# A change to a kernel

A Trainium2 kernel in raw Bass. Each change is traced through the code before it is run; then its result is given, and at the end why.

## The inputs

From the reference program:

~~~python
D_MODEL = 1024
BATCH = 1
SEQ = 512
DEPTH = 2
D_MIX = D_MODEL
NSA_HEADS = 6
NSA_KV_HEADS = 2
NSA_HPG = NSA_HEADS // NSA_KV_HEADS
NSA_DH = 64
NSA_CMP_LEN = 32
NSA_CMP_STRIDE = 16
NSA_SLC_LEN = 64
NSA_TOPN = 16
NSA_WINDOW = 512
NSA_Q_BLOCK = 64
NSA_FORCE = 1.0e4
MLA_HEADS = 6
MLA_Q_LORA = 256
MLA_KV_LORA = 128
MLA_NOPE = 64
MLA_ROPE = 32
MLA_VDIM = 64
MLA_Q_BLOCK = 128
ROPE_THETA = 10000.0
POOL_WINDOWS = (2, 4, 8, 16)
POOL_GROUP = 64
POOL_WIDTH = 4 * POOL_GROUP
D_FF = 4 * D_MODEL
EPS = 1e-6
NSA_Q_W = NSA_HEADS * NSA_DH
NSA_KV_W = 3 * 2 * NSA_KV_HEADS * NSA_DH
NSA_GATE_W = 3 * NSA_HEADS
IN_SPLITS = (NSA_Q_W, NSA_KV_W, NSA_GATE_W, MLA_Q_LORA, MLA_KV_LORA, MLA_ROPE, POOL_WIDTH)
P_IN = 384 + 768 + 18 + 256 + 128 + 32 + 256
kernel_name = 'hybrid_nsa_mla_pool_trunk'
_drawn_inputs = setup_inputs
def setup_inputs(seed: int = 0) -> dict:
    key = jax.random.key(seed)
    ks = jax.random.split(key, 20)
    f32 = jnp.float32
    def nrm(k, shape, s):
        return jax.random.normal(k, shape, f32) * s
    x = jax.random.normal(ks[0], (BATCH, SEQ, D_MODEL), f32)
    positions = (jnp.arange(SEQ, dtype=jnp.int32)[None, :]
                 + jax.random.randint(ks[1], (BATCH, 1), 0, 1024, dtype=jnp.int32))
    return {
        'x': x,
        'positions': positions,
        'ln1_g': 1.0 + nrm(ks[2], (DEPTH, D_MODEL), 0.05),
        'w_in': nrm(ks[3], (DEPTH, D_MODEL, P_IN), D_MODEL ** -0.5),
        'nsa_cmp_pos': nrm(ks[4], (DEPTH, 2, NSA_CMP_LEN, NSA_DH), 0.1),
        'nsa_cmp_w1': nrm(ks[5], (DEPTH, 2, NSA_CMP_LEN, NSA_DH, NSA_DH), (NSA_CMP_LEN * NSA_DH) ** -0.5),
        'nsa_cmp_w2': nrm(ks[6], (DEPTH, 2, NSA_DH, NSA_DH), NSA_DH ** -0.5),
        'mla_q_norm': 1.0 + nrm(ks[7], (DEPTH, MLA_Q_LORA), 0.05),
        'mla_w_qup': nrm(ks[8], (DEPTH, MLA_Q_LORA, MLA_HEADS * (MLA_NOPE + MLA_ROPE)), MLA_Q_LORA ** -0.5),
        'mla_kv_norm': 1.0 + nrm(ks[9], (DEPTH, MLA_KV_LORA), 0.05),
        'mla_w_kvup': nrm(ks[10], (DEPTH, MLA_KV_LORA, MLA_HEADS * (MLA_NOPE + MLA_VDIM)), MLA_KV_LORA ** -0.5),
        'pool_w': nrm(ks[11], (DEPTH, len(POOL_WINDOWS), POOL_GROUP, POOL_GROUP), POOL_GROUP ** -0.5),
        'pool_scale': 1.0 + nrm(ks[12], (DEPTH, POOL_WIDTH), 0.1),
        'w_out': nrm(ks[13], (DEPTH, D_MIX, D_MODEL), D_MIX ** -0.5),
        'ln2_g': 1.0 + nrm(ks[14], (DEPTH, D_MODEL), 0.05),
        'w_ff1': nrm(ks[15], (DEPTH, D_MODEL, D_FF), D_MODEL ** -0.5),
        'w_ff2': nrm(ks[16], (DEPTH, D_FF, D_MODEL), D_FF ** -0.5),
        'final_g': 1.0 + nrm(ks[17], (D_MODEL,), 0.05),
    }
def setup_inputs(seed=0):
    import zlib
    import numpy as np
    out = dict(_drawn_inputs(seed))
    spreads = {}
    factors = {'mla_q_norm': 8.0, 'mla_kv_norm': 5.174}
    for name, (base, spread) in spreads.items():
        noise = np.random.default_rng([zlib.crc32(name.encode()), seed]).standard_normal(out[name].shape)
        drawn = base * np.exp(spread * noise) if base else spread * noise
        out[name] = __import__('jax').numpy.asarray(drawn.astype(out[name].dtype))
    for name, factor in factors.items():
        out[name] = (out[name] * factor).astype(out[name].dtype)
    return out
~~~

## The kernel

This version passes the check below. Parts that the changes do not touch are left out, as marked.

~~~python
from contextlib import ExitStack
import numpy as np
import concourse.bass as bass
from concourse import mybir
ALU = mybir.AluOpType
ACT = mybir.ActivationFunctionType
AX_X = mybir.AxisListType.X
F32 = mybir.dt.float32
F32R = mybir.dt.float32r
BF16 = mybir.dt.bfloat16
I32 = mybir.dt.int32
P = 128
T = 512
TT = T // P
D = 1024
KT = D // P
DEPTH = 2
EPS = 1e-6
NEG = -1.0e30
NEG_GUARD = -1.0e29
ROUND = 1.5 * 2 ** 23
TINY = float(np.finfo(np.float32).tiny)
NSA_H, NSA_G, NSA_HPG, DH = 6, 2, 3, 64
CMP_LEN, CMP_STRIDE, NB = 32, 16, 32
GATE_W = 3 * NSA_H
MLA_H, NOPE, ROPE, VD = 6, 64, 32, 64
QK = NOPE + ROPE
Q_LORA, KV_LORA = 256, 128
POOL_G = 64
D_FF = 4 * D
CHUNKS = 4
C_Q, C_KV, C_GATE, C_CQ, C_CKV, C_KR, C_POOL = 0, 384, 1152, 1170, 1426, 1554, 1586
IN_UNITS = [
# ... lines 34 to 42 left out
IN_WIDTH = [256, 256, 256, 256, 256, 256, 128, 256]
X_ACT = 3
X_PIECES = 4
U_OUT = len(IN_UNITS)
U_FF = U_OUT + 4
UNITS = U_FF + 8 * CHUNKS
JOBS = [("cq0", 0), ("cq1", 1), ("ncol", 7), ("post", 6), ("ckv", 2), ("nbc", 6), ("kr", 3),
        ("kc", 0), ("vc", 1), ("gt", 5), ("mcol", 7), ("ks", 2), ("kw", 3), ("mbq", 6), ("mbk", 7),
        ("v0", 0), ("v1", 1), ("v2", 2), ("v3", 3), ("q0", 0), ("q1", 1), ("hk", 4), ("hv", 5),
        ("q2", 2), ("u0", 3), ("u1", 0),
        ("uq0", 1), ("uq1", 2), ("k2", 4), ("w2", 5), ("uq2", 3), ("uq3", 0), ("cs0", 6), ("cs1", 7),
        ("uq4", 1), ("uq5", 2), ("kn0", 3), ("kn1", 0), ("kn2", 1),
        ("vm0", 2), ("vm1", 3), ("vm2", 0), ("vm3", 1), ("py0", 4), ("py1", 5)]
N_UNITS_ATT = 2 * NSA_H + MLA_H
PAIR_OF = {}
for _h in range(NSA_H):
    PAIR_OF[2 * _h] = PAIR_OF[2 * _h + 1] = _h // 2
for _h in range(MLA_H):
    PAIR_OF[2 * NSA_H + _h] = NSA_H // 2 + _h // 2
for _s in range(N_UNITS_ATT + 2):
    if _s < N_UNITS_ATT:
        JOBS += [(f"s{_s}a", 0), (f"s{_s}b", 1), (f"s{_s}c", 2)]
    if _s == 0:
        JOBS += [("ct0", 4), ("ct1", 5)]
    if 1 <= _s <= N_UNITS_ATT:
        JOBS += [(f"t{_s - 1}a", 3), (f"t{_s - 1}b", 4), (f"t{_s - 1}c", 5)]
    if _s >= 2 and (_s == 2 or PAIR_OF[_s - 2] != PAIR_OF[_s - 3]):
        JOBS += [(f"o{PAIR_OF[_s - 2]}", 6 + PAIR_OF[_s - 2] % 2)]
JOBS += [(f"x{m}", m % 4) for m in range(KT)]
JOBS += [("ncol2", 7), ("nbc2", 6)]
FF_JOBS = [(f"f{m}", m % 4) for m in range(KT)] + [(f"g{m}", m % 4) for m in range(KT)]
PRE_JOBS = [("par", 7)] + [(f"p{m}", m % 7) for m in range(KT)]
POST_JOBS = [("ncol3", 7)] + [(f"y{n}", n) for n in range(2 * TT)]
PAR0 = KT
PAR_L = 2 * KT + 5
G_LN2, G_NEXT, G_QN, G_KVN, G_PS = 0, KT, 2 * KT, 2 * KT + 2, 2 * KT + 3
K_ID, K_CM, K_RC, K_INVW, K_INVF, K_SIGN, K_ONE = 0, 128, 256, 288, 290, 291, 292
K_W = 293
S_TILES = [(3, 0, 0, 0), (2, 1, 0, 512), (0, 1, 384, 896), (1, 2, 0, 1024)]
S_PSUM = {i: c for i, _, c, _ in S_TILES}
S_COL = {i: c for i, _, _, c in S_TILES}
T_TILES = [(0, 0, 0, 0), (1, 1, 0, 512), (3, 1, 384, 896), (2, 2, 0, 1024)]
T_COL = {j: c for j, _, _, c in T_TILES}
PW = 1280
def bank_counts(jobs):
    return [sum(b == k for _, b in jobs) for k in range(8)]
class Psum:
    def __init__(self):
        self.pre, self.body = bank_counts(PRE_JOBS), bank_counts(JOBS)
        self.ff = bank_counts(FF_JOBS)
        self.layer = [a + CHUNKS * f for a, f in zip(self.body, self.ff)]
        self.place = {}
        for jobs, base, kind in ((PRE_JOBS, [0] * 8, "pre"), (JOBS, self.pre, "layer"),
                                 (FF_JOBS, [a + b for a, b in zip(self.pre, self.body)], "ff"),
                                 (POST_JOBS, [a + DEPTH * b for a, b in zip(self.pre, self.layer)], "post")):
            seen = list(base)
            for name, b in jobs:
                self.place[name] = (b, seen[b], kind)
                seen[b] += 1
    def bank(self, name):
        return self.place[name][0]
    def before(self, name, l=0, c=0):
        b, n, kind = self.place[name]
        if kind in ("pre", "post"):
            return n
        v = l * self.layer[b] + n
        return v + c * self.ff[b] if kind == "ff" else v
PS = Psum()
class Chain:
    def __init__(self, eng, sem, per_layer, base=0):
        self.eng, self.sem, self.per, self.base, self.n, self.l = eng, sem, per_layer, base, 0, 0
    def layer(self, l):
        self.n, self.l = 0, l
    def link(self, ins):
        ins.then_inc(self.sem, 1)
        self.n += 1
        self.eng.wait_ge(self.sem, self.l * self.per + self.base + self.n)
def build(nc, x, positions, ln1_g, w_in, nsa_cmp_pos, nsa_cmp_w1, nsa_cmp_w2, mla_q_norm, mla_w_qup,
          mla_kv_norm, mla_w_kvup, pool_w, pool_scale, w_out, ln2_g, w_ff1, w_ff2, final_g,
          consts, tri, out):
    with ExitStack() as ctx:
        top = [-(-nc.sbuf_base // 32) * 32]
        def at_(name, shape, dt, offset):
            return nc.alloc_sbuf_tensor_at(name, shape, dt, offset=offset)
        def size(shape, dt):
            return int(np.prod(shape[1:])) * (2 if dt == BF16 else 4)
        def sb(name, shape, dt=F32):
            t = at_(name, shape, dt, top[0])
            t_off[name] = top[0]
            top[0] += -(-size(shape, dt) // 32) * 32
            return t
        t_off = {}
        def sem(name):
            return ctx.enter_context(nc.semaphore(name))
        xT = sb("xT", [P, KT, T])
        XH, XL = sb("XH", [P, KT, T], F32R), sb("XL", [P, KT, T], F32R)
        BH, BL = sb("BH", [P, KT, T], F32R), sb("BL", [P, KT, T], F32R)
        raw = sb("raw", [P, 2, KT, 256])
        WH, WL = sb("WH", [P, 2, KT, 256], F32R), sb("WL", [P, 2, KT, 256], F32R)
        io = sb("io", [P, TT, D])
        PT = sb("PT", [P, 2, PW])
        rs = sb("rs", [P, T])
        sqt = sb("sqt", [P, 3, T])
# ... lines 146 to 149 left out
        KSH = sb("KSH", [P, 2, 2, T], F32R)
        VN = sb("VN", [P, TT, 256])
        gates = sb("gates", [P, TT, GATE_W])
# ... lines 153 to 156 left out
        KB = sb("KB", [P, NSA_H // 2, 2 * NB])
        vcr = sb("vcr", [P, 2, DH])
        pos2 = sb("pos2", [P, 2 * CMP_LEN])
        pw = sb("pw", [P, 2, P])
        params, gl = sb("params", [P, PAR0 + DEPTH * PAR_L]), sb("gl", [P, PAR_L])
# ... lines 162 to 165 left out
        cmx, csm = sb("cmx", [P, 4 * NSA_H]), sb("csm", [P, 4 * NSA_H])
        assert top[0] <= nc.sbuf_usable_end, (top[0], nc.sbuf_usable_end)
        def over(name, shape, dt, host, skip=0):
            return at_(name, shape, dt, t_off[host] + skip)
        QM = over("QM", [P, MLA_H, T], F32, "XH")
        KM = over("KM", [P, MLA_H, T], F32, "XL")
        wq = over("wq", [P, 2, MLA_H, P], F32, "BH")
        wkv = over("wkv", [P, 2, MLA_H, 64], F32, "BH", 6144)
        w2 = over("w2", [DH, 3, DH], F32, "BH", 9216)
        KSL = [over(f"KSL{b}", [P, 2, T], F32R, t, 6 * T * 4) for b, t in enumerate(("XH", "XL"))]
        QS = [over(f"QS{h}", [P, T], F32R, "BL", h * T * 4) for h in range(4)] +\
             [over(f"QS{h}", [P, T], F32R, "BH", (h - 2) * T * 4) for h in range(4, NSA_H)]
        kraw = over("kraw", [P, 2, T], F32, "io", 10240)
        bcmp = over("bcmp", [P, 2, 16, 2 * NB], F32, "BL")
        sc = over("sc", [P, TT, NSA_H, NB], F32, "BL", 8192)
        hx, hg = (over(n, [DH, 2, 2 * NB], F32, "BL", 11264 + 512 * k) for k, n in enumerate(["hx", "hg"]))
        pr = over("pr", [P, 2, PW], F32, "io")
        VM = over("VM", [P, TT, MLA_H * VD], F32, "io", 10240)
        pa, pb = (over(n, [P, 2, T + CMP_STRIDE], F32, "io", k * 4224) for k, n in enumerate(["pa", "pb"]))
        prs = over("prs", [2 * CMP_LEN, P], F32, "io", 9024)
        w1 = over("w1", [P, 2, 16, DH], F32, "PT")
        krz, krt = over("krz", [P, T], F32, "PTc"), over("krt", [P, T], F32, "PTc", 2048)
        relu, asq = (over(n, [P, 2, T], F32, "io", k * 4096) for k, n in enumerate(["relu", "asq"]))
        prow = over("prow", [P, P], F32, "sqt")
        trif = over("trif", [P, P], F32, "sqt", 512)
# ... lines 191 to 195 left out
        psum = ctx.enter_context(nc.psum_tensor("psum", [P, 8, 512], F32))
        def f32(ap):
            return ap.bitcast(F32)
        def rot(h):
            if h % 2:
                return up[64:96, 0, CMP_STRIDE:], up[64:96, 1, CMP_STRIDE:]
            return kcv[64:96, 0, 0:T], kcv[64:96, 1, 0:T]
# ... lines 203 to 218 left out
        kh_ready, kl_ready = sem("kh_ready"), sem("kl_ready")
        qh_ready, ql_ready = sem("qh_ready"), sem("ql_ready")
        gates_ready = sem("gates_ready")
# ... lines 222 to 224 left out
        pool_add, pooled_ready = sem("pool_add"), sem("pooled_ready")
        qrot_ready, qm_ready = sem("qrot_ready"), sem("qm_ready")
        csub_ready, cexp_ready, cp_ready = sem("csub_ready"), sem("cexp_ready"), sem("cp_ready")
        max_ready, fac_ready, p_ready = sem("max_ready"), sem("fac_ready"), sem("p_ready")
        bh_ready = sem("bh_ready")
# ... lines 230 to 234 left out
        def plain_waits(eng, *waits):
            values = [(s, eng.to_reg(v)) for s, v in waits]
            eng.wait_ge(const_loaded, 48)
            for s, v in values:
                eng.wait_ge(s, v)
        def free_before(name, l):
            return moved[PS.bank(name)], PS.before(name, l)
        def wait_full(eng, name, l=0, c=0):
            eng.wait_ge(full[PS.bank(name)], PS.before(name, l, c) + 1)
        def wait_moved(eng, name, l=0, c=0):
            eng.wait_ge(moved[PS.bank(name)], PS.before(name, l, c) + 1)
        def release(ins, name):
            ins.then_inc(moved[PS.bank(name)], 1)
        B_PL = KT + KT * CHUNKS
        B_ORDER = [6, 7, 0, 1, 2, 3, 4, 5]
        NSMALL = 15
        DVE_PRE, DVE_PL = 15, 99
        POOL_PRE, POOL_PL = 0, 5
        def split_counts(n, l, c=0):
            hi, lo = (1, 1) if n < 0 else (n + 3, n + 2)
            return (w_hi, l * HI_PL + c * 8 + hi), (w_lo, l * UNITS + c * 8 + lo)
        HI_PL = UNITS + 1
        def raw_count(n):
            return sum(len(IN_UNITS[k]) if k < U_OUT else 1 for k in range(n % 2, n + 1, 2))
        RAW_PL = [raw_count(UNITS - 2), raw_count(UNITS - 1)]
# ... lines 260 to 268 left out
            def par(row, src):
                r = src.rearrange("(r p) -> r p", p=P)
                sp.dma_start(prow[row:row + r.shape[0], :], r).then_inc(par_loaded, 16)
# ... lines 272 to 279 left out
            def load(n, l, pieces):
                plain_waits(sp, *split_counts(n - 2, l), *([(w_lo0, l + 1)] if n == 2 else []))
                col = 0
                for src, width in pieces:
                    sp.dma_start(raw[:, n % 2, :, col:col + width],
                                 src.rearrange("(k p) n -> p k n", p=P)).then_inc(raw_loaded[n % 2], 16)
                    col += width
            def load_in(n, l):
                load(n, l, [(w_in[l, :, a:a + w], w) for a, w in IN_UNITS[n]])
            def load_ff(l, c):
                for u in range(8):
                    plain_waits(sp, *split_counts(U_FF + u - 2, l, c))
                    if u < 4:
                        src = w_ff1[l, :, bass.ds(c * D + 256 * u, 256)]
                    else:
                        src = w_ff2[l, bass.ds(c * D, D), 256 * (u - 4):256 * (u - 3)]
                    sp.dma_start(raw[:, u % 2, :, :], src.rearrange("(k p) n -> p k n", p=P))\
                      .then_inc(raw_loaded[u % 2], 16)
# ... lines 298 to 331 left out
        def _(pe):
            def begin(name, l=0, c=0):
                pe.wait_ge(moved[PS.bank(name)], PS.before(name, l, c))
                return psum[:, PS.bank(name), :]
            def done(mm, name):
                mm.then_inc(full[PS.bank(name)], 1)
            def three(o, wh, wl, h, lo, first, last):
                pe.matmul(o, wh, h, start=first, stop=False)
                pe.matmul(o, wl, h, start=False, stop=False)
                return pe.matmul(o, wh, lo, start=False, stop=last)
            def unit_split(n, l, c=0):
                for s, v in split_counts(n, l, c):
                    pe.wait_ge(s, v)
            def dense(name, slot, half, l, c=0, H=XH, L=XL, tiles=None, order=range(KT), first=True, last=True):
                o = begin(name, l, c) if first else psum[:, PS.bank(name), :]
                for n, k in enumerate(order):
                    if tiles is not None:
                        tiles(k)
                    cols = slice(half * P, (half + 1) * P)
                    mm = three(o, WH[:, slot, k, cols], WL[:, slot, k, cols], H[:, k, :], L[:, k, :],
                               first and n == 0, last and n == len(order) - 1)
                if last:
                    done(mm, name)
            def columns(name, l=0):
                o = begin(name, l)
                for t in range(TT):
                    mm = pe.matmul(o[:, t:t + 1], rs[:, t * P:(t + 1) * P], ones, start=True, stop=True)
                done(mm, name)
            def spread(name, k, l=0):
                o = begin(name, l)
                done(pe.matmul(o, ones.to_broadcast([P, P]), sqt[:, k, :], start=True, stop=True), name)
# ... lines 363 to 372 left out
            def attention(l):
                def operands(u):
                    if u < 2 * NSA_H:
                        h, br = u // 2, u % 2
                        g = h // NSA_HPG
                        return QS[h], (KSH[:, br, g, :], KSL[br][:, g, :])
                    h = u - 2 * NSA_H
                    return QM[0:QK, h, :], (KM[0:QK, h, :],)
                def scores(u):
# ... lines 382 to 387 left out
                    if u == 2 * NSA_H:
                        pe.wait_ge(qm_ready, l * MLA_H + MLA_H)
                        pe.wait_ge(kr_spread, l + 1)
                        for t in range(TT):
                            wait_moved(pe, f"vm{t}", l)
                    for i, b, col, _ in S_TILES:
                        name = f"s{u}{'abc'[b]}"
# ... lines 395 to 401 left out
                def transposes(u):
                    pe.wait_ge(p_ready, l * 4 * N_UNITS_ATT + 4 * (u + 1))
                    for j, b, col, _ in T_TILES:
                        name = f"t{u}{'abc'[b]}"
                        o = begin(name, l) if col == 0 else psum[:, 3 + b, :]
                        for i in range(j, TT):
                            mm = pe.transpose(o[:, col + (i - j) * P:col + (i - j + 1) * P],
                                              pr[:, u % 2, S_COL[i] + j * P:S_COL[i] + (j + 1) * P], ident)
                        if col or b != 1:
                            done(mm, name)
                def values(u):
                    pair = PAIR_OF[u]
                    name = f"o{pair}"
                    if u == 0 or PAIR_OF[u - 1] != pair:
                        begin(name, l)
                    nsa = u < 2 * NSA_H
                    h = u // 2 if nsa else u - 2 * NSA_H
                    r = (h % 2) * 64
                    o = psum[r:r + 64, PS.bank(name), :]
                    first = (not nsa) or u % 2 == 0
                    for b in "abc":
                        wait_moved(pe, f"t{u}{b}", l)
                    if nsa and u % 2 == 0:
                        q, b = (h % 4) * NB, h // 4
                        pe.matmul(o, vcr[q:q + NB, b, :], PTc[q:q + NB, b, :], start=True, stop=False)
                        first = False
                    last = (not nsa) or u % 2 == 1
                    for j in range(TT):
                        n = T - j * P
                        if nsa:
                            g = (u % 2) * 2 + h // NSA_HPG
                            v = VN[:, j, g * DH:(g + 1) * DH]
                        else:
                            v = VM[:, j, h * VD:(h + 1) * VD]
                        mm = pe.matmul(o[:, j * P:T], v, PT[:, u % 2, T_COL[j]:T_COL[j] + n],
                                       start=first and j == 0, stop=last and j == TT - 1)
                    if u + 1 == N_UNITS_ATT or PAIR_OF[u + 1] != pair:
                        done(mm, name)
                for s in range(N_UNITS_ATT + 2):
                    if s < N_UNITS_ATT:
                        scores(s)
                    if s == 0:
                        pe.wait_ge(cp_ready, l + 1)
                        pe.wait_ge(kr_spread, l + 1)
                        for b, n in ((0, 4), (1, 2)):
# ... lines 447 to 453 left out
                        unit_split(U_OUT, l)
                        dense("x0", 0, 0, l, 0, BH, BL, lambda k: mixed(k, l), B_ORDER[:6], last=False)
                    if 1 <= s <= N_UNITS_ATT:
                        transposes(s - 1)
                    if s >= 2:
                        values(s - 2)
            def hidden(k, l, c):
                pe.wait_ge(bh_ready, l * B_PL + c * KT + (KT + k + 1))
                pe.wait_ge(bl_ready, l * (KT * CHUNKS) + c * KT + (k + 1))
            def mixed(k, l):
                pe.wait_ge(bh_ready, l * B_PL + B_ORDER.index(k) + 1)
                wait_moved(pe, f"o{k}" if k < 6 else f"py{k - 6}", l)
            def gained(k, l):
                pe.wait_ge(xh_ready, l * 2 * KT + (k + 1))
                pe.wait_ge(xl_ready, l * 2 * KT + (k + 1))
            def ff_chunk(l, c):
                for m in range(2, KT):
                    if m % 2 == 0:
                        unit_split(U_FF + m // 2, l, c)
                    dense(f"f{m}", (m // 2) % 2, m % 2, l, c)
                for m in range(KT):
                    if m % 2 == 0:
                        unit_split(U_FF + 4 + m // 2, l, c)
                    dense(f"g{m}", (m // 2) % 2, m % 2, l, c, BH, BL,
                          (lambda k: hidden(k, l, c)) if m == 0 else None)
            with pe.Fori(0, DEPTH) as l:
# ... lines 480 to 540 left out
                def up_q(h):
                    o = begin(f"uq{h}", l)
                    for k in range(2):
                        mm = pe.matmul(o, wq[:, k, h, :], cq[:, k, :], start=(k == 0), stop=(k == 1))
                    done(mm, f"uq{h}")
# ... lines 546 to 572 left out
                wait_moved(pe, "mbk", l)
                for p in range(3):
                    done(pe.matmul(begin(f"kn{p}", l), wkv[:, 0, 2 * p:2 * p + 2, :].rearrange("p h c -> p (h c)"), ckv[:], start=True, stop=True), f"kn{p}")
                for t in range(TT):
                    done(pe.matmul(begin(f"vm{t}", l)[:, 0:MLA_H * VD], ckv[:, t * P:(t + 1) * P], wkv[:, 1, :, :].rearrange("p h c -> p (h c)"),
                                   start=True, stop=True), f"vm{t}")
                pe.wait_ge(pooled_ready, l * 2 + 2)
                for k in range(2):
                    done(pe.matmul(begin(f"py{k}", l), pw[:, k, :], pb[:, k, CMP_STRIDE:], start=True, stop=True), f"py{k}")
                attention(l)
                dense("x0", 0, 0, l, 0, BH, BL, lambda k: mixed(k, l), B_ORDER[6:], first=False)
                for m in range(1, KT):
                    if m % 2 == 0:
                        unit_split(U_OUT + m // 2, l)
                    dense(f"x{m}", (m // 2) % 2, m % 2, l, 0, BH, BL)
# ... lines 588 to 614 left out
        def _(act):
            def copy(o, i, **kw):
                return act.activation(o, i, ACT.Copy, **kw)
            def split_hi(n, l, job, c=None):
                s = n % 2
                if c is None:
# ... lines 621 to 628 left out
                for a in ((0, P) if n == 0 else (0,)):
                    b = P if n == 0 and a == 0 else w
                    copy(WH[:, s, :, a:b], raw[:, s, :, a:b]).then_inc(w_hi, 1)
            def prep(m, norm, gain):
                copy(XH[:, m, :], xT[:, m, :], scale=gain).then_inc(xh_ready, 1)
                if m >= 2:
                    act.wait_ge(sq_added, norm * KT + (m - 1))
                act.activation(sqt[:, m % 2, :], xT[:, m, :], ACT.Square).then_inc(sq_ready, 1)
            act.wait_ge(trig_arg, 1)
            act.activation(sintab[:], trig[:, 1, :], ACT.Sin).then_inc(sin_ready, 1)
# ... lines 639 to 650 left out
            def ff_chunk(l, c, last):
                for m in range(KT):
                    wait_moved(act, f"f{m}", l, c)
                    act.activation(BH[:, m, :], relu[:, m % 2, :], ACT.Square).then_inc(bh_ready, 1)
                    if m % 2:
                        split_hi(U_FF + m // 2 + 2, l, (f"f{m}", l, c), c)
                for m in range(KT):
                    if last:
                        wait_moved(act, f"g{m}", l, c)
                        prep(m, l * 2 + 2, gl[:, G_NEXT + m:G_NEXT + m + 1])
                    if m % 2 and not (last and m // 2 >= 2):
                        split_hi(U_FF + 4 + m // 2 + 2, l, (f"g{m}", l, c), c)
            with act.Fori(0, DEPTH) as l:
                def queries_high(h):
                    rows = slice((h % 2) * DH, (h % 2) * DH + DH)
                    wait_moved(act, f"q{h // 2}", l)
                    copy(QS[h][rows, :], qT[rows, h // 2, :]).then_inc(qh_ready, 1)
                split_hi(0, l, None)
                split_hi(1, l, None)
# ... lines 670 to 673 left out
                for k, (src, name) in enumerate(((cq[:, 0, :], "cq0"), (cq[:, 1, :], "cq1"), (ckv[:], "ckv"))):
                    wait_moved(act, name, l)
                    act.activation(sqt[:, k, :], src, ACT.Square).then_inc(msq_ready, 1)
                split_hi(4, l, ("vc", l))
                wait_full(act, "gt", l)
# ... lines 679 to 699 left out
                def up_q(h):
                    wait_full(act, f"uq{h}", l)
                    release(copy(QM[:, h, :], psum[:, PS.bank(f"uq{h}"), :]), f"uq{h}")
# ... lines 703 to 706 left out
                act.wait_ge(csub_ready, l + 1)
                act.activation(sc[:], sc[:], ACT.Exp).then_inc(cexp_ready, 1)
                for p in range(3):
                    wait_full(act, f"kn{p}", l)
                    copy(KM[0:NOPE, 2 * p, :], psum[0:NOPE, PS.bank(f"kn{p}"), :])
                    release(copy(KM[0:NOPE, 2 * p + 1, :], psum[NOPE:P, PS.bank(f"kn{p}"), :]), f"kn{p}")
                for k in range(2):
                    wait_full(act, f"py{k}", l)
                    copy(BH[:, 6 + k, :], psum[:, PS.bank(f"py{k}"), :], scale=gl[:, G_PS + k:G_PS + k + 1])\
                        .then_inc(bh_ready, 1)
                for s in range(N_UNITS_ATT + 3):
                    if s == 2:
                        wait_full(act, "vm3", l)
                        queries_high(4)
                        queries_high(5)
                    if s == 1:
# ... lines 723 to 735 left out
                    if 1 <= s <= N_UNITS_ATT:
                        u = s - 1
                        wait_full(act, f"t{u}a", l)
                        release(copy(PT[:, u % 2, 0:512], psum[:, 3, :]), f"t{u}a")
                        wait_full(act, f"t{u}c", l)
                        release(copy(PT[:, u % 2, 1024:PW], psum[:, 5, 0:256]), f"t{u}c")
                    u = s - 3
                    if u >= 0 and (u + 1 == N_UNITS_ATT or PAIR_OF[u + 1] != PAIR_OF[u]):
                        pair = PAIR_OF[u]
                        wait_full(act, f"o{pair}", l)
                        copy(BH[:, pair, :], psum[:, PS.bank(f"o{pair}"), :]).then_inc(bh_ready, 1)
                for m in range(KT):
                    wait_moved(act, f"x{m}", l)
# ... lines 749 to 755 left out
                ff_chunk(l, CHUNKS - 1, True)
            copy(identr[:], ident).then_inc(identr_ready, 1)
            act.wait_ge(rcol_ready, 2 * DEPTH + 1)
            for t in range(TT):
                n = 2 * t
                wait_full(act, f"y{n}")
                copy(io[:, t, 0:512], psum[:, PS.bank(f"y{n}"), :], scale=rcol[:, t:t + 1]).then_inc(y_act, 1)
        @block.gpsimd
        def _(pool):
            chain = Chain(pool, pool_step, POOL_PL)
            def copy(o, i, r=slice(0, P)):
                one = ct[r, K_ONE:K_ONE + 1]
                for _ in i.shape[2:]:
                    one = one.unsqueeze(1)
                return pool.tensor_tensor(o, i, one.to_broadcast(list(i.shape)), ALU.mult)
            pool.memset(KB[:], 0.0)
            pool.memset(pw[:], 0.0).then_inc(zeros_set, 1)
            pool.memset(kcv[:, :, T:], 0.0).then_inc(w_hi, 1)
            pool.memset(up[:, :, 0:CMP_STRIDE], 0.0).then_inc(w_lo, 1)
            pool.wait_ge(const_loaded, 48)
            pool.tensor_copy(identb[:], ident).then_inc(masks_set, 1)
            pool.tensor_copy(trib[:], trif[:]).then_inc(masks_set, 1)
            def split_lo(n, l, c=None):
                pool.wait_ge(*split_counts(n, l, 0 if c is None else c)[0])
                w = IN_WIDTH[n] if n < U_OUT else 256
                s, a = n % 2, P if n == 0 else 0
                pool.tensor_tensor(WL[:, s, :, a:w], raw[:, s, :, a:w], f32(WH[:, s, :, a:w]), ALU.subtract)\
                    .then_inc(w_lo, 1)
            def add_square(m, norm):
                pool.wait_ge(sq_ready, norm * KT + (m + 1))
                if m == 0:
                    copy(rs[:], sqt[:, 0, :]).then_inc(sq_added, 1)
                else:
                    pool.wait_ge(sq_added, norm * KT + m)
                    pool.tensor_tensor(rs[:], rs[:], sqt[:, m % 2, :], ALU.add).then_inc(sq_added, 1)
            for m in range(KT):
                add_square(m, 0)
            def ff_chunk(l, c, last):
                for m in range(KT):
                    wait_moved(pool, f"f{m}", l, c)
                    pool.tensor_tensor(asq[:, m % 2, :], relu[:, m % 2, :], relu[:, m % 2, :], ALU.mult)\
                        .then_inc(asq_ready, 1)
                    if m % 2:
                        split_lo(U_FF + m // 2 + 2, l, c)
                for m in range(KT):
                    if last:
                        add_square(m, l * 2 + 2)
                    if m % 2 and not (last and m // 2 >= 2):
                        split_lo(U_FF + 4 + m // 2 + 2, l, c)
            with pool.Fori(0, DEPTH) as l:
# ... lines 806 to 808 left out
                kr = raw[:, 1, :, 192:256]
                copy(kr[:, :, 32:48], kr[:, :, 16:32]).then_inc(kr_cols, 1)
                copy(kr[:, :, 48:64], kr[:, :, 0:16]).then_inc(kr_cols, 1)
                split_lo(1, l)
                pool.wait_ge(small_loaded, (l + 1) * (16 * NSMALL))
                for g in range(2):
                    copy(wq[:, g, :, QK:QK + 16], wq[:, g, :, QK - 16:QK])
                    copy(wq[:, g, :, QK + 16:P], wq[:, g, :, NOPE:NOPE + 16]).then_inc(wq_cols, 1)
                split_lo(2, l)
                split_lo(3, l)
# ... lines 819 to 823 left out
                E = T + CMP_STRIDE
                for k in range(2):
# ... lines 826 to 828 left out
                    if k:
                        chain.link(last)
                        chain.link(pool.tensor_tensor(pa[:, k, 8:E], pb[:, k, 8:E], pb[:, k, 4:E - 4], ALU.add))
                        last = pool.tensor_tensor(pb[64:P, k, 16:E], pa[64:P, k, 16:E], pa[64:P, k, 8:E - 8], ALU.add)
                    last.then_inc(pool_add, 1)
                pool.wait_ge(pool_add, l * 2 + 2)
                split_lo(9, l)
                pool.wait_ge(*split_counts(9, l)[1])
# ... lines 837 to 839 left out
                for u in range(N_UNITS_ATT):
                    for k, (i, _, _, pc) in enumerate(S_TILES):
                        if k < 2:
                            pool.wait_ge(fac_ready, l * 2 * N_UNITS_ATT + 2 * u + k + 1)
                        n = P * (i + 1)
                        p = pr[:, u % 2, pc:pc + n]
                        pool.tensor_tensor(p, p, fac[:, u % 2, i:i + 1].to_broadcast([P, n]), ALU.mult)\
                            .then_inc(p_ready, 1)
                    if 1 <= u <= MLA_H:
                        h = u - 1
                        a, b = rot(h)
                        pool.wait_ge(p_ready, l * 4 * N_UNITS_ATT + 4 * (u + 1))
                        pool.wait_ge(qrot_ready, l * MLA_H + h + 1)
                        pool.tensor_tensor(QM[64:96, h, :], a, b, ALU.add).then_inc(qm_ready, 1)
                        pool.wait_ge(qm_ready, l * MLA_H + h + 1)
                for m in range(KT):
                    add_square(m, l * 2 + 1)
# ... lines 857 to 863 left out
        def _(dve):
            chain = Chain(dve, dve_step, DVE_PL, DVE_PRE)
            def bank(name):
                return psum[:, PS.bank(name), :]
            def low(m, gain, need):
                dve.wait_ge(xh_ready, need)
                dve.scalar_tensor_tensor(out=XL[:, m, :], in0=xT[:, m, :], scalar=gain, in1=f32(XH[:, m, :]),
                                         op0=ALU.mult, op1=ALU.subtract).then_inc(xl_ready, 1)
            def rsqrt(n, o, ready):
                a, t, y = na[:, 0:n], nt[:, 0:n], ni[:, 0:n]
                chain.link(dve.tensor_scalar(y, a.bitcast(I32), 1, None, ALU.logical_shift_right))
                chain.link(dve.tensor_scalar(y, y, -1.0, float(0x5f3759df), ALU.mult, ALU.add))
                y = y.bitcast(F32)
                for k in range(3):
                    chain.link(dve.tensor_tensor(t, y, y, ALU.mult))
                    chain.link(dve.tensor_tensor(t, t, a, ALU.mult))
                    chain.link(dve.tensor_scalar(t, t, -0.5, 1.5, ALU.mult, ALU.add))
                    if k < 2:
                        chain.link(dve.tensor_tensor(y, y, t, ALU.mult))
                dve.tensor_tensor(o, y, t, ALU.mult).then_inc(*ready)
            def residual_norm(name, norm, spread, l=0):
                wait_full(dve, name, l)
                release(dve.tensor_scalar(na[:, 0:TT], bank(name)[:, 0:TT], 1.0 / D, EPS, ALU.mult, ALU.add), name)
                wait_moved(dve, name, l)
                rsqrt(TT, rcol[:, 0:TT], (rcol_ready, 1))
                dve.wait_ge(rcol_ready, norm + 1)
                if spread:
                    for t in range(TT):
                        d = dve.tensor_scalar(sqt[:, 0, t * P:(t + 1) * P], ident, rcol[:, t:t + 1], None, ALU.mult)
                    d.then_inc(diag_ready, 1)
# ... lines 894 to 903 left out
            for r, quarter in ((r0, 0.0), (r1, 0.25)):
# ... lines 905 to 909 left out
                chain.link(dve.tensor_scalar(r, r, float(2.0 * np.pi * quarter), 3.1415925, ALU.add, ALU.min))
                dve.tensor_scalar(r, r, -3.1415925, None, ALU.max).then_inc(trig_arg, 1)
            wait_full(dve, "par")
            n = PAR0 + DEPTH * PAR_L
            release(dve.tensor_copy(params[:], bank("par")[:, 0:n]), "par")
            def moved_in(m):
                wait_full(dve, f"p{m}")
                release(dve.tensor_copy(xT[:, m, :], bank(f"p{m}")), f"p{m}")
# ... lines 918 to 943 left out
            with dve.Fori(0, DEPTH) as l:
# ... lines 945 to 955 left out
                def scaled(name, o):
                    wait_full(dve, name, l)
                    release(dve.tensor_tensor(o, bank(name), rs[:], ALU.mult), name)
                def queries(k):
                    name = f"q{k}"
                    wait_full(dve, name, l)
                    release(dve.scalar_tensor_tensor(out=qT[:, k, :], in0=bank(name), scalar=DH ** -0.5, in1=rs[:],
                                                     op0=ALU.mult, op1=ALU.mult), name)
                def queries_low(h):
                    r = (h % 2) * DH
                    dve.wait_ge(qh_ready, l * NSA_H + h + 1)
                    dve.tensor_tensor(QS[h][DH - r:2 * DH - r, :], qT[r:r + DH, h // 2, :], f32(QS[h][r:r + DH, :]),
                                      ALU.subtract).then_inc(ql_ready, 1)
# ... lines 969 to 1013 left out
                chain.link(dve.tensor_scalar(gates[:], gates[:], 1.0, None, ALU.add))
                dve.reciprocal(gates[:], gates[:]).then_inc(gates_ready, 1)
                queries(0)
                queries(1)
# ... lines 1018 to 1034 left out
                scaled("u1", up[:, 1, CMP_STRIDE:])
                def rotate(h):
                    wait_moved(dve, f"uq{h}", l)
                    if h >= 2:
                        dve.wait_ge(qm_ready, l * MLA_H + h - 1)
                    a, b = rot(h)
                    chain.link(dve.tensor_tensor(a, QM[64:96, h, :], costab[64:96, :], ALU.mult))
                    dve.tensor_tensor(b, QM[96:128, h, :], sintab[96:128, :], ALU.mult).then_inc(qrot_ready, 1)
# ... lines 1043 to 1077 left out
                for g in range(2):
                    for br in range(2):
                        if br == 0:
                            dve.wait_ge(kl_ready, l * 8 + 2 * g + 2)
                        dve.tensor_copy(KSL[br][(1 - g) * DH:(2 - g) * DH, g, :], KSL[br][g * DH:(g + 1) * DH, g, :])\
                           .then_inc(kl_ready, 1)
                dve.wait_ge(pool_add, l * 2 + 2)
                for k in range(2):
                    for half, s in ((0, pa), (1, pb)):
                        r = slice(half * 64, half * 64 + 64)
                        head, rest = slice(CMP_STRIDE, 2 * CMP_STRIDE), slice(2 * CMP_STRIDE, T + CMP_STRIDE)
                        rc = ct[r, K_RC + k * 16:K_RC + (k + 1) * 16]
                        chain.link(dve.tensor_tensor(pb[r, k, 0:CMP_STRIDE], s[r, k, head], rc, ALU.mult))
                        dve.tensor_tensor(pb[r, k, head], pb[r, k, 0:CMP_STRIDE], up[r, k, head], ALU.subtract)
                        d = dve.scalar_tensor_tensor(out=pb[r, k, rest], in0=s[r, k, rest],
                                                     scalar=ct[r, K_INVW + k:K_INVW + k + 1], in1=up[r, k, rest],
                                                     op0=ALU.mult, op1=ALU.subtract)
                    d.then_inc(pooled_ready, 1)
                dve.wait_ge(cexp_ready, l + 1)
                chain.link(dve.tensor_reduce(csm[:], scv, AX_X, ALU.add))
                chain.link(dve.tensor_scalar(csm[:], csm[:], TINY, None, ALU.max))
                chain.link(dve.reciprocal(csm[:], csm[:]))
                dve.wait_ge(gates_ready, l + 1)
                csv = csm[:].rearrange("p (t h) -> p t h", t=TT)
                chain.link(dve.tensor_tensor(csv, csv, gates[:, :, 0:GATE_W:3], ALU.mult))
                dve.tensor_tensor(scv, scv, csm[:].unsqueeze(2).to_broadcast([P, TT * NSA_H, NB]), ALU.mult)\
                   .then_inc(cp_ready, 1)
                for t in range(TT):
                    wait_full(dve, f"vm{t}", l)
                    release(dve.tensor_copy(VM[:, t, :], bank(f"vm{t}")[:, 0:MLA_H * VD]), f"vm{t}")
                for k in range(2):
                    dve.wait_ge(bh_ready, l * B_PL + k + 1)
                    release(dve.scalar_tensor_tensor(out=BL[:, 6 + k, :], in0=bank(f"py{k}"),
                                                     scalar=gl[:, G_PS + k:G_PS + k + 1], in1=f32(BH[:, 6 + k, :]),
                                                     op0=ALU.mult, op1=ALU.subtract), f"py{k}")
                def transposed(u):
                    wait_full(dve, f"t{u}b", l)
                    release(dve.tensor_copy(PT[:, u % 2, 512:1024], psum[:, 4, :]), f"t{u}b")
                for s in range(N_UNITS_ATT + 3):
                    if s < N_UNITS_ATT:
                        k = s % 2
# ... lines 1119 to 1133 left out
                    if s == 2:
                        queries_low(4)
                        queries_low(5)
                    if s == 1:
                        wait_full(dve, "ct1", l)
                        release(dve.tensor_copy(PTc[0:2 * NB, 1, :], bank("ct1")[0:2 * NB, :]), "ct1")
                    if s < N_UNITS_ATT:
                        for b, part in (("a", slice(3, 4)), ("c", slice(0, 3))):
                            wait_moved(dve, f"s{s}{b}", l)
                            d = dve.reciprocal(fac[:, k, part], ssum[:, k, part])
                            if nsa:
                                chain.link(d)
                                col = 3 * (s // 2) + 1 + s % 2
                                d = dve.tensor_tensor(fac[:, k, part], fac[:, k, part], gates[:, part, col], ALU.mult)
                            d.then_inc(fac_ready, 1)
                            if b == "a" and s:
                                transposed(s - 1)
                    if s == N_UNITS_ATT:
                        transposed(s - 1)
                    if 1 <= s <= MLA_H:
                        rotate(s - 1)
                    u = s - 3
                    if u >= 0 and (u + 1 == N_UNITS_ATT or PAIR_OF[u + 1] != PAIR_OF[u]):
                        pair = PAIR_OF[u]
                        dve.wait_ge(bh_ready, l * B_PL + 3 + pair)
                        release(dve.tensor_tensor(BL[:, pair, :], bank(f"o{pair}"), f32(BH[:, pair, :]), ALU.subtract),
                                f"o{pair}")
# ... lines 1161 to 1164 left out
                residual_norm("ncol2", l * 2 + 1, True, l)
                plain_waits(dve, (moved[PS.bank("nbc2")], PS.before("nbc2", l) + 1))
                with dve.Fori(0, CHUNKS - 1) as c:
                    ff_chunk(l, c, False)
# ... lines 1169 to 1199 left out
_INS = ["x", "positions", "ln1_g", "w_in", "nsa_cmp_pos", "nsa_cmp_w1", "nsa_cmp_w2", "mla_q_norm", "mla_w_qup",
        "mla_kv_norm", "mla_w_kvup", "pool_w", "pool_scale", "w_out", "ln2_g", "w_ff1", "w_ff2", "final_g"]
def kernel(**inputs):
    import concourse.bacc as _bacc
    from concourse.bass_utils import run_bass_kernel_spmd as _run
    nc = _bacc.Bacc("TRN2", target_bir_lowering=False, num_devices=1)
    arrays = {n: np.ascontiguousarray(inputs[n]) for n in _INS}
    arrays["consts"], arrays["tri"] = tables()
    args = [nc.dram_tensor(f"in_{n}", a.shape, mybir.dt.from_np(a.dtype), kind="ExternalInput").ap()
            for n, a in arrays.items()]
    out = nc.dram_tensor("out_0", (1, T, D), F32, kind="ExternalOutput").ap()
    build(nc, *args, out)
    r = _run(nc, [{f"in_{n}": a for n, a in arrays.items()}], core_ids=[0])
    return r.results[0]["out_0"]
~~~

## The check

Each version is built for the chip and then run in the instruction-level simulator with its race detector on. The run must end, and the outputs must be finite and agree with the reference within bounds. A version can fail by a data race, a semaphore race, a deadlock, NaN or inf, wrong values, a read of memory that it has not written, or a refusal by the build. The simulator fills memory that was never written with NaN and refuses most reads of bytes that still belong to an earlier tile. The race detector takes semaphore waits and drains, with what follows from them, as order. Queue order serves between TensorE's matmuls and transposes, except in the row-tile case below; on another engine it does not order a compute instruction's write after an earlier compute instruction's read, whatever the distance. It also counts as data races, when nothing orders them, two engines on one PSUM bank and 32-partition quadrant, reads included; two matmuls from different row tiles of one tiling mode into one bank and quadrant; and two Pool instructions in which different Q7 cores both read or both write the same 16 partitions, the cores being counted from each operand's start partition. A wait on an engine's compute instruction covers its earlier compute instructions. Most reads of SBUF or PSUM bytes last written under another tensor's name are refused, padding included.

## Change 1, to the kernel above

~~~diff
--- before.py
+++ after.py
@@ -52,7 +52,7 @@
         ("q2", 2), ("u0", 3), ("u1", 0),
         ("uq0", 1), ("uq1", 2), ("k2", 4), ("w2", 5), ("uq2", 3), ("uq3", 0), ("cs0", 6), ("cs1", 7),
         ("uq4", 1), ("uq5", 2), ("kn0", 3), ("kn1", 0), ("kn2", 1),
-        ("vm0", 2), ("vm1", 3), ("vm2", 0), ("vm3", 1), ("py0", 4), ("py1", 5)]
+        ("vm0", 2), ("vm1", 3), ("vm2", 0), ("vm3", 1)]
 N_UNITS_ATT = 2 * NSA_H + MLA_H
 PAIR_OF = {}
 for _h in range(NSA_H):
@@ -66,6 +66,8 @@
         JOBS += [("ct0", 4), ("ct1", 5)]
     if 1 <= _s <= N_UNITS_ATT:
         JOBS += [(f"t{_s - 1}a", 3), (f"t{_s - 1}b", 4), (f"t{_s - 1}c", 5)]
+    if _s in (1, 2):
+        JOBS += [(f"py{_s - 1}", 7)]
     if _s >= 2 and (_s == 2 or PAIR_OF[_s - 2] != PAIR_OF[_s - 3]):
         JOBS += [(f"o{PAIR_OF[_s - 2]}", 6 + PAIR_OF[_s - 2] % 2)]
 JOBS += [(f"x{m}", m % 4) for m in range(KT)]
@@ -175,13 +177,14 @@
         KSL = [over(f"KSL{b}", [P, 2, T], F32R, t, 6 * T * 4) for b, t in enumerate(("XH", "XL"))]
         QS = [over(f"QS{h}", [P, T], F32R, "BL", h * T * 4) for h in range(4)] +\
              [over(f"QS{h}", [P, T], F32R, "BH", (h - 2) * T * 4) for h in range(4, NSA_H)]
-        kraw = over("kraw", [P, 2, T], F32, "io", 10240)
+        kraw = over("kraw", [P, 2, T], F32, "io")
         bcmp = over("bcmp", [P, 2, 16, 2 * NB], F32, "BL")
         sc = over("sc", [P, TT, NSA_H, NB], F32, "BL", 8192)
         hx, hg = (over(n, [DH, 2, 2 * NB], F32, "BL", 11264 + 512 * k) for k, n in enumerate(["hx", "hg"]))
         pr = over("pr", [P, 2, PW], F32, "io")
         VM = over("VM", [P, TT, MLA_H * VD], F32, "io", 10240)
-        pa, pb = (over(n, [P, 2, T + CMP_STRIDE], F32, "io", k * 4224) for k, n in enumerate(["pa", "pb"]))
+        pa = over("pa", [P, 2, T + CMP_STRIDE], F32, "PT", PW * 4)
+        pb = over("pb", [P, 2, T + CMP_STRIDE], F32, "sqt")
         prs = over("prs", [2 * CMP_LEN, P], F32, "io", 9024)
         w1 = over("w1", [P, 2, 16, DH], F32, "PT")
         krz, krt = over("krz", [P, T], F32, "PTc"), over("krt", [P, T], F32, "PTc", 2048)
@@ -457,6 +460,11 @@
                         transposes(s - 1)
                     if s >= 2:
                         values(s - 2)
+                    if s in (1, 2):
+                        k = s - 1
+                        pe.wait_ge(pooled_ready, l * 2 + k + 1)
+                        done(pe.matmul(begin(f"py{k}", l), pw[:, k, :], pb[:, k, CMP_STRIDE:], start=True, stop=True),
+                             f"py{k}")
             def hidden(k, l, c):
                 pe.wait_ge(bh_ready, l * B_PL + c * KT + (KT + k + 1))
                 pe.wait_ge(bl_ready, l * (KT * CHUNKS) + c * KT + (k + 1))
@@ -576,9 +584,6 @@
                 for t in range(TT):
                     done(pe.matmul(begin(f"vm{t}", l)[:, 0:MLA_H * VD], ckv[:, t * P:(t + 1) * P], wkv[:, 1, :, :].rearrange("p h c -> p (h c)"),
                                    start=True, stop=True), f"vm{t}")
-                pe.wait_ge(pooled_ready, l * 2 + 2)
-                for k in range(2):
-                    done(pe.matmul(begin(f"py{k}", l), pw[:, k, :], pb[:, k, CMP_STRIDE:], start=True, stop=True), f"py{k}")
                 attention(l)
                 dense("x0", 0, 0, l, 0, BH, BL, lambda k: mixed(k, l), B_ORDER[6:], first=False)
                 for m in range(1, KT):
@@ -710,10 +715,9 @@
                     wait_full(act, f"kn{p}", l)
                     copy(KM[0:NOPE, 2 * p, :], psum[0:NOPE, PS.bank(f"kn{p}"), :])
                     release(copy(KM[0:NOPE, 2 * p + 1, :], psum[NOPE:P, PS.bank(f"kn{p}"), :]), f"kn{p}")
-                for k in range(2):
-                    wait_full(act, f"py{k}", l)
-                    copy(BH[:, 6 + k, :], psum[:, PS.bank(f"py{k}"), :], scale=gl[:, G_PS + k:G_PS + k + 1])\
-                        .then_inc(bh_ready, 1)
+                for t in range(TT):
+                    wait_full(act, f"vm{t}", l)
+                    release(copy(VM[:, t, :], psum[:, PS.bank(f"vm{t}"), 0:MLA_H * VD]), f"vm{t}")
                 for s in range(N_UNITS_ATT + 3):
                     if s == 2:
                         wait_full(act, "vm3", l)
@@ -739,6 +743,11 @@
                         release(copy(PT[:, u % 2, 0:512], psum[:, 3, :]), f"t{u}a")
                         wait_full(act, f"t{u}c", l)
                         release(copy(PT[:, u % 2, 1024:PW], psum[:, 5, 0:256]), f"t{u}c")
+                    if s in (2, 3):
+                        k = s - 2
+                        wait_full(act, f"py{k}", l)
+                        copy(BH[:, 6 + k, :], psum[:, PS.bank(f"py{k}"), :], scale=gl[:, G_PS + k:G_PS + k + 1])\
+                            .then_inc(bh_ready, 1)
                     u = s - 3
                     if u >= 0 and (u + 1 == N_UNITS_ATT or PAIR_OF[u + 1] != PAIR_OF[u]):
                         pair = PAIR_OF[u]
@@ -845,8 +854,8 @@
                         p = pr[:, u % 2, pc:pc + n]
                         pool.tensor_tensor(p, p, fac[:, u % 2, i:i + 1].to_broadcast([P, n]), ALU.mult)\
                             .then_inc(p_ready, 1)
-                    if 1 <= u <= MLA_H:
-                        h = u - 1
+                    if 3 <= u < 3 + MLA_H:
+                        h = u - 3
                         a, b = rot(h)
                         pool.wait_ge(p_ready, l * 4 * N_UNITS_ATT + 4 * (u + 1))
                         pool.wait_ge(qrot_ready, l * MLA_H + h + 1)
@@ -1081,8 +1090,17 @@
                             dve.wait_ge(kl_ready, l * 8 + 2 * g + 2)
                         dve.tensor_copy(KSL[br][(1 - g) * DH:(2 - g) * DH, g, :], KSL[br][g * DH:(g + 1) * DH, g, :])\
                            .then_inc(kl_ready, 1)
-                dve.wait_ge(pool_add, l * 2 + 2)
-                for k in range(2):
+                dve.wait_ge(cexp_ready, l + 1)
+                chain.link(dve.tensor_reduce(csm[:], scv, AX_X, ALU.add))
+                chain.link(dve.tensor_scalar(csm[:], csm[:], TINY, None, ALU.max))
+                chain.link(dve.reciprocal(csm[:], csm[:]))
+                dve.wait_ge(gates_ready, l + 1)
+                csv = csm[:].rearrange("p (t h) -> p t h", t=TT)
+                chain.link(dve.tensor_tensor(csv, csv, gates[:, :, 0:GATE_W:3], ALU.mult))
+                dve.tensor_tensor(scv, scv, csm[:].unsqueeze(2).to_broadcast([P, TT * NSA_H, NB]), ALU.mult)\
+                   .then_inc(cp_ready, 1)
+                def pooled(k):
+                    dve.wait_ge(pool_add, l * 2 + k + 1)
                     for half, s in ((0, pa), (1, pb)):
                         r = slice(half * 64, half * 64 + 64)
                         head, rest = slice(CMP_STRIDE, 2 * CMP_STRIDE), slice(2 * CMP_STRIDE, T + CMP_STRIDE)
@@ -1093,23 +1111,6 @@
                                                      scalar=ct[r, K_INVW + k:K_INVW + k + 1], in1=up[r, k, rest],
                                                      op0=ALU.mult, op1=ALU.subtract)
                     d.then_inc(pooled_ready, 1)
-                dve.wait_ge(cexp_ready, l + 1)
-                chain.link(dve.tensor_reduce(csm[:], scv, AX_X, ALU.add))
-                chain.link(dve.tensor_scalar(csm[:], csm[:], TINY, None, ALU.max))
-                chain.link(dve.reciprocal(csm[:], csm[:]))
-                dve.wait_ge(gates_ready, l + 1)
-                csv = csm[:].rearrange("p (t h) -> p t h", t=TT)
-                chain.link(dve.tensor_tensor(csv, csv, gates[:, :, 0:GATE_W:3], ALU.mult))
-                dve.tensor_tensor(scv, scv, csm[:].unsqueeze(2).to_broadcast([P, TT * NSA_H, NB]), ALU.mult)\
-                   .then_inc(cp_ready, 1)
-                for t in range(TT):
-                    wait_full(dve, f"vm{t}", l)
-                    release(dve.tensor_copy(VM[:, t, :], bank(f"vm{t}")[:, 0:MLA_H * VD]), f"vm{t}")
-                for k in range(2):
-                    dve.wait_ge(bh_ready, l * B_PL + k + 1)
-                    release(dve.scalar_tensor_tensor(out=BL[:, 6 + k, :], in0=bank(f"py{k}"),
-                                                     scalar=gl[:, G_PS + k:G_PS + k + 1], in1=f32(BH[:, 6 + k, :]),
-                                                     op0=ALU.mult, op1=ALU.subtract), f"py{k}")
                 def transposed(u):
                     wait_full(dve, f"t{u}b", l)
                     release(dve.tensor_copy(PT[:, u % 2, 512:1024], psum[:, 4, :]), f"t{u}b")
@@ -1137,6 +1138,8 @@
                     if s == 1:
                         wait_full(dve, "ct1", l)
                         release(dve.tensor_copy(PTc[0:2 * NB, 1, :], bank("ct1")[0:2 * NB, :]), "ct1")
+                    if s < 2:
+                        pooled(s)
                     if s < N_UNITS_ATT:
                         for b, part in (("a", slice(3, 4)), ("c", slice(0, 3))):
                             wait_moved(dve, f"s{s}{b}", l)
@@ -1150,8 +1153,14 @@
                                 transposed(s - 1)
                     if s == N_UNITS_ATT:
                         transposed(s - 1)
-                    if 1 <= s <= MLA_H:
-                        rotate(s - 1)
+                    if 3 <= s < 3 + MLA_H:
+                        rotate(s - 3)
+                    if s in (2, 3):
+                        k = s - 2
+                        dve.wait_ge(bh_ready, l * B_PL + k + 1)
+                        release(dve.scalar_tensor_tensor(out=BL[:, 6 + k, :], in0=bank(f"py{k}"),
+                                                         scalar=gl[:, G_PS + k:G_PS + k + 1], in1=f32(BH[:, 6 + k, :]),
+                                                         op0=ALU.mult, op1=ALU.subtract), f"py{k}")
                     u = s - 3
                     if u >= 0 and (u + 1 == N_UNITS_ATT or PAIR_OF[u + 1] != PAIR_OF[u]):
                         pair = PAIR_OF[u]
~~~

### Trace

1. The diff by hunk.
   - JOBS: `py0`, `py1` leave banks 4 and 5 and become bank 7 jobs in rounds 1 and 2.
   - Overlays: `kraw` moves to io byte 0, `pa` to PT byte 5120, `pb` to sqt byte 0.
   - PE: the `pooled_ready` wait and the py matmuls go into `attention`, at s = 1 and 2.
   - ACT: the vm copies replace the py copies; py copies go to s = 2 and 3.
   - Pool: the QM add moves from u = 1..6 to u = 3..8.
   - DVE: the compressed softmax comes first, `pooled(k)` runs at s = 0 and 1, the vm copies go, `rotate` moves to s = 3..8, and the BL writes go to s = 2 and 3.

2. Bank 7 counts. JOBS order there is ncol, mcol, mbk, cs1, py0, py1, o1, o3 and so on. `begin("py0")` waits for cs1's release and `begin("py1")` for py0's. Pair 1 starts at u = 4, so o1 begins at s = 6 on PE, behind py1. Banks 4 and 5 go from k2 and w2 straight to ct0 and ct1. `bank_counts` and `place` derive from the same list, so the totals agree.

3. Can the py handshake lock? PE at s = 1 waits `pooled_ready` l*2+1, which DVE gives at s = 0; at s = 2 it waits l*2+2, given at s = 1. PE at s = 2 does scores(2), transposes(1), values(0), then waits for py0's release. ACT at s = 2 needs t1a and t1c, already issued by PE, then copies py0. DVE at s = 2 needs the s2 banks and t1b, also issued, then `bh_ready` l*B_PL+1 and releases. py1 then runs; ACT takes it at s = 3 and DVE follows. There is no cycle in these lines.

4. Increment order of `bh_ready`. ACT gives py0 as 1 (s = 2), py1 as 2 (s = 3) and pair 0 as 3 (u = 3, s = 6). DVE waits k+1 and 3+pair, and `mixed` uses `B_ORDER.index(k) + 1` with 6, 7 first. The values match, and all come from ACT.

5. vm on ACT. vm0..3 use banks 2, 3, 0, 1, whose prior jobs uq5, kn0, kn1, kn2 are released by ACT before its new loop. PE issues the vm matmuls without any need of py now. `begin("s0a")` and its peers wait for the releases, so DVE cannot be on those banks at that time. Each `full`/`moved` handoff separates ACT's increment from later ones. At s = 12 PE still waits `wait_moved(pe, f"vm{t}")`.

6. VM bytes. VM is 4*384*4 = 6144 bytes at io 10240..16384; pr ends at 10240, and kraw (4096 bytes) is now at 0..4096. Did ACT's early VM write hit a live buffer? Only the old kraw place would have been hit, and it has moved. The prior layer's VM reads finish before o8 is full, for which ACT waited.

7. kraw at io 0. Overlapped are relu (0..4096) and pr slot 0. In the prior layer relu is read by ACT and Pool; the low-half work on DVE needs the results signalled by `bh_ready` and `asq_ready`, though the body of that ff_chunk is left out. prs at 9024 and asq at 4096 are clear of it. pr slot 0 is first written for scores(0), behind PE's score matmuls, which need the KSH/KSL values derived from kraw. The exact waits in `scores` are left out; the printed KSL copies on DVE wait `kl_ready` and precede every DVE step of round 0.

8. pa at PT 5120. Its size is 2*528*4 = 4224, ending at 9344 of 10240. PT slot 0 is 0..5120, so the unit 0 copies miss it. Slot 1 is written first for u = 1 at s = 2. Is that after `pooled(1)` read pa? PE transposes(1) wait for p_ready 8, Pool needs both fac increments of u = 1, and DVE issues those at s = 1 after `pooled(1)`. ACT waits t1a and DVE waits t1b, so both writes are ordered by semaphores, including DVE's own write after its own read.

9. w1 covers PT 0..8192, and pa overlaps w1's second half (4096..8192). Pool's writes need hv's matmul finished. Pool reads `up`, produced by `scaled("u0")` and `scaled("u1")` on DVE after full u0/u1; JOBS puts hk and hv ahead of both. The PE order there and Pool's waits are left out. A wait on u's release would cover hv, PE matmuls completing in order. PT reads after that see 1280 fresh columns per slot, S and T tiles covering 0..1280.

10. pb at sqt 0..4224: slots 0, 1 and 128 bytes of slot 2. PE's earlier readers in the layer are the spreads for nbc, mbq, mbk and the mcol sums, all ahead of u0 in JOBS, so the same wait covers them. trif and prow are consumed in the preamble. Later writers are `prep` Squares after x0 and the diag of ncol2; ACT has by then waited full py1, which follows PE's read and DVE's `pooled(1)`. sqt[2] is rewritten by the ckv Square before its next read. Whether a left-out line uses sqt inside attention is not printed.

11. `pooled(0)` now waits pool_add of only l*2+1. Pool may be at k = 1, writing pa[:, 1] and pb[:, 1], while DVE touches index 0: disjoint bytes. The `last` of k = 0 carries the increment and a wait on it covers Pool's earlier pa write. Inside, where `s` is `pb`, the chain link separates the read of `head` from its overwrite, and `rest` is done in place. PE reads pb[:, k, 16:], fully written under the name pb.

12. Does rotate clobber `up` while live? rotate(1) at s = 4 writes up[64:96]. pooled(1) read it at s = 1 on DVE; queue order does not serve there. Between them DVE waits `bh_ready` +2 at s = 3, which follows PE's py1, which follows `pooled_ready` 2. The order is explicit. rotate(0) writes kcv at s = 3, after the compression matmuls, behind many waits.

13. Pool and rotate pace. Pool u = 3 waits qrot 1, given by DVE at s = 3 after its fac increments and before its `bh_ready` wait. rotate(h), h >= 2, at s = h+3 waits qm h-1, given by Pool at u = h+1. The last is u = 8, and scores(12) needs all 6. No lock.

14. Chain counts. DVE links are reordered only; the total stays 99, and the counter follows program order. The softmax moved ahead waits `cexp_ready`, which ACT gives before anything touching py or vm, and `gates_ready`, which comes earlier on DVE.

15. BH[:, 6:8] and BL[:, 6:8] start at byte 12288. wkv ends at 9216, w2 at 9984, QS5 at 8192, sc at 11264, hx/hg at 12288. No overlap. ACT and DVE read bank 7 in turn, through `bh_ready`.

16. Weighing. No fault follows from the printed lines. The riskiest new access is Pool's write of pa and pb over w1 and sqt; it rests on the dependency through u0/u1, whose wait is unprinted. For the later side, `pe.wait_ge(p_ready, ...)` in `transposes` closes the PT slot 1 reuse. A pass is expected; a data race on the overlays is the main alternative.

Verdict before the run: it passes the check (chance of passing: 77 in 100).

### Result

The version passed the check.

## Why change 1 passed

A near version failed with a data race:

~~~text
RaceCondition: Single-core race (core 0)
WRITE(VM_110) without proper synchronization with prior op READ(kraw_104) which is DVE instruction #131, but this WRITE is only synchronized with DVE instructions through #130.
Prior Instruction I-5601 : DVE TensorTensor wait:S[kh_ready]>=R[DVE_tmp_5598] out=[dt.float32r@KSL0_96_set:[[1024, 64], [1, 512]]] in=[dt.float32@kraw_104_set:[[1024, 64], [1, 512]], dt.float32@KSH_67_set:[[2048, 64], [1, 512]]] op=AluOpType.subtract  update:S[kl_ready]++1
[cut]
~~~

From that version to this one:

~~~diff
--- before.py
+++ after.py
@@ -178,5 +178,5 @@
         QS = [over(f"QS{h}", [P, T], F32R, "BL", h * T * 4) for h in range(4)] +\
              [over(f"QS{h}", [P, T], F32R, "BH", (h - 2) * T * 4) for h in range(4, NSA_H)]
-        kraw = over("kraw", [P, 2, T], F32, "io", 10240)
+        kraw = over("kraw", [P, 2, T], F32, "io")
         bcmp = over("bcmp", [P, 2, 16, 2 * NB], F32, "BL")
         sc = over("sc", [P, TT, NSA_H, NB], F32, "BL", 8192)
~~~

The easiest place to break is VM, bytes 10240 to 16384 of `io`. Change 1 moves its copies from DVE to ACT and issues them before the attention rounds. The line that keeps this safe is `kraw = over("kraw", [P, 2, T], F32, "io")`, which puts kraw at 0 to 4096.

The near version kept kraw at 10240 to 14336, inside VM. Its message names WRITE(VM_110) against READ(kraw_104), the DVE subtract I-5601 (#131) that forms KSL0, with the writer ordered only through DVE #130. ACT's `wait_full` on `vm{t}` and its earlier `csub_ready` wait did not cover that read. The rule comes from the check: overlapping accesses on two engines, at least one of them a write, need a semaphore path.

In the kernel before change 1, kraw and VM shared those bytes too, but DVE made both accesses. Its own waits lay between, such as `dve.wait_ge(kl_ready, l * 8 + 2 * g + 2)`, on the semaphore the subtract increments.

Byte 0 is free because the same change moves `pa` and `pb` from `io` to PT and `sqt`. kraw now shares bytes with slot 0 of pr. The order there likely comes through the scores needing KSL; those waits are not printed.

On a chip. No chip run of this version is shown, and a pass in the simulator leaves that open.

The trace in hindsight. Step 6 decided it: VM's bytes, the early ACT write, and the old kraw place as the one that would be hit. It did not say why ACT's waits miss the read.

Two false details. Step 6: "before o8 is full"; six pairs exist, so the last is o5. Step 9: "overlaps w1's second half (4096..8192)"; pa starts at 5120, so the overlap is 5120 to 8192.

Steps 7, 9 and 10 rested on left-out lines: the waits in `scores`, Pool's waits before its pa and pb writes, and other uses of `sqt`. The pass settles these for the simulator's detector.

To carry over. When copies into an overlaid buffer move to another engine, list every reader of the bytes beneath and check that the new writer waits, directly or through another engine's waits, on a semaphore raised by the last read or by a later compute instruction or drain of the reading engine; the old engine's own waits do not carry over.
